# A change to a kernel

A Trainium2 kernel in raw Bass. Each change is traced through the code before it is run; then its result is given, and at the end why.

## The inputs

From the reference program:

~~~python
D_MODEL = 1024
BATCH = 1
SEQ = 256
DEPTH = 1
CHUNK = 64
CONV_WIDTH = 1024
CONV_K = 3
SSM_WIDTH = 512
SSM_GROUP = 16
SSM_GROUPS = SSM_WIDTH // SSM_GROUP
SSM_STATE = 64
DT_MIN = 1e-3
DT_MAX = 1e-1
N_BRANCHES = 2
IN_COLS = 3 * CONV_WIDTH + SSM_WIDTH + N_BRANCHES * D_MODEL
N_EXPERT_GROUPS = 4
EXPERTS_PER_GROUP = 8
N_EXPERTS = N_EXPERT_GROUPS * EXPERTS_PER_GROUP
EXPERT_FF = 512
TOP_K_INNER = 2
EPS = 1e-6
kernel_name = "hybrid_conv_s5_hiermoe_block"
_drawn_inputs = setup_inputs
def setup_inputs(seed: int = 0) -> dict:
    key = jax.random.key(seed)
    ks = jax.random.split(key, 24)
    f32 = jnp.float32
    nrm = lambda k, shape, scale: jax.random.normal(k, shape, f32) * scale
    L_, D = DEPTH, D_MODEL
    G, N, H = SSM_GROUPS, SSM_STATE, SSM_GROUP
    return {
        "x": nrm(ks[0], (BATCH, SEQ, D), 1.0),
        "norm_mix": 1.0 + nrm(ks[1], (L_, D), 0.01),
        "w_in": nrm(ks[2], (L_, D, IN_COLS), D ** -0.5),
        "conv_w": nrm(ks[3], (L_, CONV_K, 1, CONV_WIDTH), CONV_K ** -0.5),
        "conv_b": nrm(ks[4], (L_, CONV_WIDTH), 0.01),
        "w_conv_out": nrm(ks[5], (L_, CONV_WIDTH, D), CONV_WIDTH ** -0.5),
        "ssm_a_re": -0.5 + nrm(ks[6], (L_, G, N), 0.01),
        "ssm_a_im": jnp.pi * jnp.arange(N, dtype=f32)[None, None, :] + nrm(ks[7], (L_, G, N), 0.01),
        "ssm_log_dt": jax.random.uniform(ks[8], (L_, G), f32, math.log(DT_MIN), math.log(DT_MAX)),
        "ssm_b_re": nrm(ks[9], (L_, G, N, H), (2 * H) ** -0.5),
        "ssm_b_im": nrm(ks[10], (L_, G, N, H), (2 * H) ** -0.5),
        "ssm_c_re": nrm(ks[11], (L_, G, H, N), (2 * N) ** -0.5),
        "ssm_c_im": nrm(ks[12], (L_, G, H, N), (2 * N) ** -0.5),
        "ssm_d": nrm(ks[13], (L_, SSM_WIDTH), 1.0),
        "w_glu_a": nrm(ks[14], (L_, SSM_WIDTH, D), SSM_WIDTH ** -0.5),
        "w_glu_b": nrm(ks[15], (L_, SSM_WIDTH, D), SSM_WIDTH ** -0.5),
        "gate_bias": nrm(ks[16], (L_, N_BRANCHES, D), 0.01),
        "w_o": nrm(ks[17], (L_, D, D), D ** -0.5),
        "norm_ffn": 1.0 + nrm(ks[18], (L_, D), 0.01),
        "w_route_group": nrm(ks[19], (L_, D, N_EXPERT_GROUPS), D ** -0.5),
        "b_route_group": nrm(ks[20], (L_, N_EXPERT_GROUPS), 0.01),
        "w_route_expert": nrm(ks[21], (L_, D, N_EXPERTS), D ** -0.5),
        "b_route_expert": nrm(ks[22], (L_, N_EXPERTS), 0.01),
        "w_gate": nrm(jax.random.fold_in(ks[23], 0), (L_, N_EXPERTS, D, EXPERT_FF), D ** -0.5),
        "w_up": nrm(jax.random.fold_in(ks[23], 1), (L_, N_EXPERTS, D, EXPERT_FF), D ** -0.5),
        "w_down": nrm(jax.random.fold_in(ks[23], 2), (L_, N_EXPERTS, EXPERT_FF, D), EXPERT_FF ** -0.5),
        "norm_final": 1.0 + nrm(jax.random.fold_in(ks[23], 3), (D,), 0.01),
    }
def setup_inputs(seed=0):
    import zlib
    import numpy as np
    out = dict(_drawn_inputs(seed))
    spreads = {}
    factors = {'conv_b': 3.541,
     'ssm_a_re': 64.0,
     'ssm_log_dt': 16.452,
     'ssm_b_re': 25.32,
     'ssm_b_im': 17.075,
     'ssm_c_im': 12.059,
     'gate_bias': 8.0,
     'norm_ffn': 2.712,
     'b_route_group': 3.612,
     'b_route_expert': 8.0,
     'norm_final': 34.49,
     'ssm_a_im': 4.196,
     'ssm_c_re': 8.0}
    for name, (base, spread) in spreads.items():
        noise = np.random.default_rng([zlib.crc32(name.encode()), seed]).standard_normal(out[name].shape)
        drawn = base * np.exp(spread * noise) if base else spread * noise
        out[name] = __import__('jax').numpy.asarray(drawn.astype(out[name].dtype))
    for name, factor in factors.items():
        out[name] = (out[name] * factor).astype(out[name].dtype)
    return out
~~~

## The kernel

This version passes the check below. Parts that the changes do not touch are left out, as marked.

~~~python
from contextlib import ExitStack
import concourse.bass as bass
from concourse import mybir
D = 1024
T = 256
P = 128
KD = D // P
TB = T // P
SSM = 512
YB = SSM // P
GROUPS, STATE, GH = 32, 64, 16
ST = GROUPS * STATE // P
NEG, EG, NE = 4, 8, 32
# ... lines 14 to 21 left out
PACKS = NE // PACK
PACK_UNITS = 12
ROUND_UNITS = PACKS * PACK_UNITS
BODY_PACKS = 2
# ... lines 26 to 36 left out
R_GMIX, R_CONVW, R_CONVB, R_GATEB, R_SSMD, R_ARE, R_AIM, N_ROWS = 0, 8, 32, 40, 56, 60, 76, 92
EVEN_BANKS, ODD_BANKS = (0, 1, 4, 5), (2, 3, 6, 7)
N_MAIN = 48
S5_LAG = 2
def mixer_schedule():
    order, step = [], 0
    for g in range(N_MAIN):
        order.append(("main", g))
        if g >= 4 and g % 2 == 0 and step < ST + S5_LAG:
            order.append(("s5", step))
            step += 1
    while step < ST + S5_LAG:
# ... lines 49 to 51 left out
def block_kernel(nc, x_in, norm_mix, w_in, conv_w, conv_b, w_conv_out, a_re, a_im, log_dt, b_re, b_im,
# ... lines 53 to 61 left out
    with ctx:
        def sb(name, shape, dt=f32):
            return ctx.enter_context(nc.sbuf_tensor(name, shape, dt))
        def sem(name):
            return ctx.enter_context(nc.semaphore(name))
        ring = sb("ring", [P, RING, UNIT])
        hT = sb("hT", [P, KD, T])
        mixed = sb("mixed", [P, KD, T])
        rows = sb("rows", [N_ROWS, P])
        cols = sb("cols", [P, 128])
        logdt_row = sb("logdt_row", [1, GROUPS])
        ident = sb("ident", [P, P])
        ones = sb("ones", [P, P])
        upper = sb("upper", [P, P])
        s5c = sb("s5c", [P, 16, ST])
        dt_t = sb("dt_t", [P, ST])
# ... lines 78 to 84 stand in the diff
        xs = sb("xs", [P, 2, T])
        v_sb = sb("v_sb", [P, 2, T + 2])
        ct = sb("ct", [P, 2, T])
        gate = sb("gate", [P, 2, T])
        stat = sb("stat", [P, 12])
        halfneg = sb("halfneg", [P, 2])
        wr = sb("wr", [P, KD, NEG + NE])
        br = sb("br", [P, NEG + NE])
        rs = sb("rs", [P, 16, TB])
        iota = sb("iota", [P, NE])
        slot_no = sb("slot_no", [P, SLOTS])
        cnt_f = sb("cnt_f", [P, 1])
        most = sb("most", [P, 1], i32)
        def region(name, n):
            flat = sb(name, [P, n])
# ... lines 100 to 107 left out
            return view
        x_region = region("x_region", TB * D)
        x_sb = x_region(0, TB, D)
        rtmp = x_region(0, 4, T)
        turned = x_region(4 * T, 2, 2, T)
# ... lines 113 to 119 stand in the diff
        btmp = z_region(512, 4, ST, GH)
        cld = z_region(1536, 2, YB, STATE)
        z_sb = z_region(0, KD, T)
        u_region = region("u_region", D)
        uT = u_region(0, YB, T)
        g_ffn = u_region(0, D)
        y_region = region("y_region", D)
        yT = y_region(0, YB, T)
        g_fin = y_region(0, D)
        bt_region = region("bt_region", YB * 2 * P)
        BT = bt_region(0, YB, 2, P)
        rt = bt_region(0, TB, 12, NE)
        ct_region = region("ct_region", 2 * YB * P)
        CT = ct_region(0, 2, YB, P)
        sel = ct_region(0, TB, PACK, SLOTS)
        wsel = ct_region(256, TB, PACK, SLOTS)
        member = ct_region(512, TB, NE)
        weight = ct_region(576, TB, NE)
        rank = ct_region(640, TB, NE)
# ... lines 139 to 141 left out
        xT = rot_region(0, KD, P)
# ... lines 143 to 147 left out
        bank = [ctx.enter_context(nc.psum_tensor(f"bank{i}", [P, 512], f32)) for i in range(8)]
# ... lines 149 to 155 left out
        ffn_in = sem("ffn_in")
        fin_in = sem("fin_in")
# ... lines 158 to 161 left out
        sumsq = sem("sumsq")
        meansq = sem("meansq")
        rstd = sem("rstd")
# ... lines 165 to 188 left out
        s_ready = sem("s_ready")
        q_used = sem("q_used")
# ... lines 191 to 199 left out
        ga_used = sem("ga_used")
        gb_psum = sem("gb_psum")
        gb_ready = sem("gb_ready")
        glu_psum = sem("glu_psum")
        glu_sig = sem("glu_sig")
# ... lines 205 to 210 stand in the diff
        expin_ready = sem("expin_ready")
        exp_ready = sem("exp_ready")
        member_ready = sem("member_ready")
        rank_psum = sem("rank_psum")
        most_ready = sem("most_ready")
# ... lines 216 to 224 left out
        act_ready = sem("act_ready")
        actT_psum = sem("actT_psum")
        actT_ready = sem("actT_ready")
        down_psum = sem("down_psum")
        y_act = sem("y_act")
# ... lines 230 to 236 stand in the diff
        def mix_loaded(eng, u):
            eng.wait_ge(loaded[u % RING], 16 * (u // RING + 1))
        def w8(u):
            return mix_slot(u).rearrange("p (k n) -> p k n", k=KD)
        def w4(u):
            return mix_slot(u).rearrange("p (k n) -> p k n", k=4)
# ... lines 243 to 248 stand in the diff
            def in_cols(c0):
                return w_in[0].rearrange("(k p) n -> p k n", p=P)[:, :, c0:c0 + 512]
            xbc = [in_cols(part * D + half * 512) for half in range(2) for part in range(3)]
            co = w_conv_out[0].rearrange("(k p) n -> p k n", p=P)
            wo = w_o[0].rearrange("(k p) n -> p k n", p=P)
# ... lines 254 to 258 left out
            for r, n, src in ((R_GMIX, KD, norm_mix[0]), (R_CONVW, 3 * KD, conv_w[0].rearrange("a b c -> (a b c)")),
                              (R_CONVB, KD, conv_b[0]), (R_GATEB, 2 * KD, gate_bias[0].rearrange("a c -> (a c)")),
                              (R_SSMD, YB, ssm_d[0]), (R_ARE, ST, a_re[0].rearrange("g n -> (g n)")),
                              (R_AIM, ST, a_im[0].rearrange("g n -> (g n)"))):
                sp.dma_start(rows[r:r + n, :], src.rearrange("(r c) -> r c", c=P)).then_inc(rows_in, 16)
            sp.dma_start(logdt_row[:], log_dt[0:1, :]).then_inc(rows_in, 16)
            for u, src in enumerate(sources):
                if u == 1:
                    for i, part in enumerate((b_re, b_im)):
                        sp.dma_start(bld[:, i], part[0].rearrange("(t g) n h -> (g n) t h", g=2)).then_inc(b_in, 16)
                    for i, part in enumerate((c_re, c_im)):
                        sp.dma_start(cld[:, i], part[0].rearrange("(b g) h n -> (g h) b n", g=8)).then_inc(c_in, 16)
                if u == 5:
                    sp.dma_start(wr[:, :, 0:NEG], w_rg[0].rearrange("(p k) n -> p k n", p=P)).then_inc(route_in, 16)
                    sp.dma_start(wr[:, :, NEG:], w_re[0].rearrange("(p k) n -> p k n", p=P)).then_inc(route_in, 16)
                    sp.dma_start(br[:, 0:NEG], b_rg.to_broadcast([P, NEG])).then_inc(route_in, 16)
                    sp.dma_start(br[:, NEG:], b_re_.to_broadcast([P, NE])).then_inc(route_in, 16)
                if u >= RING:
                    sp.wait_ge(units_used, u - RING + 1)
                sp.dma_start(mix_slot(u).rearrange("p (k n) -> p k n", k=src.shape[1]), src).then_inc(loaded[u % RING], 16)
# ... lines 279 to 281 left out
            def load_round(used_base):
                with sp.Fori(0, BODIES) as it:
                    for v in range(BODY_UNITS):
                        pk, w = v // PACK_UNITS, v % PACK_UNITS
                        slot = (MIX_UNITS + v) % RING
                        first = it * (BODY_PACKS * PACK) + pk * PACK
                        sp.wait_ge(units_used, used_base + it * BODY_UNITS + (v + MIX_UNITS - RING + 1))
# ... lines 289 to 293 left out
                        sp.dma_start(ring[:, slot, :].rearrange("p (e n) -> p e n", e=PACK), src)\
                            .then_inc(loaded[slot], 16)
            load_round(0)
            sp.wait_ge(most_ready, 1)
            most_r = sp.value_load(most[0:1, 0:1], min_val=0, max_val=T)
# ... lines 299 to 306 stand in the diff
        def _(pool):
            steps = [0]
            def link(ins):
                steps[0] += 1
                ins.then_inc(pool_step, 1)
# ... lines 312 to 318 stand in the diff
            nc.gpsimd.memset(lowT[:, 1], 0.0)
            nc.gpsimd.memset(highT[:, 1], 0.0)
            nc.gpsimd.memset(lowT[:, 0], 1.0)
            nc.gpsimd.memset(highT[:, 0], 1.0)
            link(nc.gpsimd.memset(ident[:], 0.0))
            nc.gpsimd.affine_select(out=ident[:], in_=ident[:], compare_op=ALU.not_equal, fill=1.0, base=0,
# ... lines 325 to 327 left out
            nc.gpsimd.iota(iota[:], pattern=[[1, NE]], base=0, channel_multiplier=0,
# ... lines 329 to 333 left out
            nc.gpsimd.tensor_tensor(stat[:, 4:6], stat[:, 2:4], halfneg[:], ALU.pow).then_inc(rstd, 1)
# ... lines 335 to 339 left out
            def rotations(b):
# ... lines 341 to 346 left out
                nc.gpsimd.tensor_tensor(o[0], lo[0], hi[0], ALU.mult)
                link(nc.gpsimd.tensor_tensor(tmp, lo[1], hi[1], ALU.mult))
                link(nc.gpsimd.tensor_tensor(o[0], o[0], tmp, ALU.subtract))
                nc.gpsimd.tensor_tensor(o[1], lo[0], hi[1], ALU.mult)
                link(nc.gpsimd.tensor_tensor(tmp, lo[1], hi[0], ALU.mult))
# ... lines 352 to 367 stand in the diff
        @block.scalar
        def _(act):
            steps = [0]
            def link(ins):
                steps[0] += 1
                ins.then_inc(act_step, 1)
                act.wait_ge(act_step, steps[0])
            for b in range(TB):
                act.dma_start(x_sb[:, b, :], x_in[0, b * P:(b + 1) * P, :]).then_inc(x_in_s[b], 16)
            for b in range(TB):
                act.wait_ge(x_in_s[b], 16)
                if b:
                    act.wait_ge(sumsq, b)
                nc.scalar.activation(sq, x_sb[:, b, :], ACT.Square, accum_out=stat[:, b:b + 1]).then_inc(sumsq, 1)
            act.wait_ge(cols_psum, 1)
            nc.scalar.activation(cols[:, 0:N_ROWS], bank[0][:, 0:N_ROWS], ACT.Copy).then_inc(cols_ready, 1)
            for g in range(2):
                ins = nc.scalar.activation(s5c[64 * g:64 * g + 64, 0, :],
                                           bank[0][64 * g:64 * g + 64, 128 + g:128 + GROUPS:2], ACT.Copy)
            ins.then_inc(cols_ready, 1)
            act.wait_ge(cols_ready, 2)
            for k in EVEN_BANKS:
                act.wait_ge(hT_psum, k - k % 2 + 2)
                nc.scalar.activation(hT[:, k, :], psum_half(8 + k), ACT.Copy,
                                     scale=cols[:, R_GMIX + k:R_GMIX + k + 1]).then_inc(hT_act, 1)
            act.wait_ge(angle_ready, 1)
            nc.scalar.activation(s5c[:, 5, :], s5c[:, 4, :], ACT.Sin)
            nc.scalar.activation(s5c[:, 6, :], s5c[:, 4, :], ACT.Sin, scale=0.5).then_inc(sines_ready, 1)
            for n in range(YB):
                act.wait_ge(u_psum, n - n % 2 + 2)
                nc.scalar.activation(uT[:, n, :], psum_half(4 + n), ACT.Copy).then_inc(u_ready, 1)
            act.wait_ge(bt_psum, 1)
            for i in range(2):
                ins = nc.scalar.activation(BT[:, :, i, :], bank[4 + i][:].rearrange("p (b n) -> p b n", b=YB), ACT.Copy)
            ins.then_inc(bt_ready, 1)
            def main(g):
                if g < 24:
                    j = g // 3
                    if g % 3 == 0:
# ... lines 407 to 409 left out
                        nc.scalar.activation(xs[:, j % 2, :], bank[2 * (j % 2)][:, 0:T], ACT.Copy).then_inc(xs_ready, 1)
                elif g < 32:
                    n = g - 24
                    act.wait_ge(ya_psum, n + 1)
                    nc.scalar.activation(mixed[:, n, :], bank[n % 4][:, 0:T], ACT.Copy).then_inc(ya_ready, 1)
# ... lines 415 to 421 left out
                else:
                    n = g - 40
                    act.wait_ge(gb_psum, n + 1)
                    nc.scalar.activation(z_sb[:, n, :], bank[n % 4][:, 0:T], ACT.Sigmoid,
                                         bias=cols[:, R_GATEB + KD + n:R_GATEB + KD + n + 1]).then_inc(gb_ready, 1)
# ... lines 427 to 434 left out
            act.wait_ge(s_ready, ST)
            act.wait_ge(rot_ready, YB)
            for b in range(TB):
                act.dma_start(x_sb[:, b, :], x_in[0, b * P:(b + 1) * P, :]).then_inc(x_in_s[b], 16)
            gelu(YB - 1)
            act.dma_start(g_ffn, norm_ffn.to_broadcast([P, D])).then_inc(ffn_in, 16)
            for n in range(KD):
# ... lines 442 to 445 left out
            act.wait_ge(glu_psum, 2 * KD)
            act.dma_start(g_fin, norm_final.unsqueeze(0).to_broadcast([P, D])).then_inc(fin_in, 16)
            for b in range(TB):
                act.wait_ge(x2_ready, 2 * (b + 1))
                act.wait_ge(sumsq, 2 + b)
                nc.scalar.activation(sq, x_sb[:, b, :], ACT.Square, accum_out=stat[:, b:b + 1]).then_inc(sumsq, 1)
# ... lines 452 to 457 stand in the diff
                    ins = nc.scalar.activation(rt[:, :, 1, 0:NEG], rt[:, :, 0, 0:NEG], ACT.Exp)
                else:
                    ins = nc.scalar.activation(rs[:, 9, :], rs[:, 8, :], ACT.Exp)
                ins.then_inc(exp_ready, 1)
            act.wait_ge(most_ready, 1)
            most_r = act.value_load(most[0:1, 0:1], min_val=0, max_val=T)
            with act.Fori(0, ROUNDS) as rnd:
                with act.If(most_r > rnd * SLOTS):
                    with act.Fori(0, BODIES) as it:
                        for pk in range(BODY_PACKS):
                            done = rnd * PACKS + it * BODY_PACKS + (pk + 1)
                            act.wait_ge(gather_psum, done)
                            nc.scalar.activation(xT[:, 0:4, :], bank[6][:].rearrange("p (k s) -> p k s", k=4),
                                                 ACT.Copy).then_inc(xT_act, 1)
                            act.wait_ge(wselT_psum, done)
                            nc.scalar.activation(wselT, bank[5][:, 0:TB * P].rearrange("p (b t) -> p b t", b=TB),
                                                 ACT.Copy).then_inc(wselT_ready, 1)
                            act.wait_ge(up_psum, done)
                            nc.scalar.activation(silu, bank[4][:], ACT.Silu).then_inc(silu_ready, 1)
                            act.wait_ge(actT_psum, done)
                            nc.scalar.activation(actT, bank[4][:].rearrange("p (c s) -> p c s", c=KF),
                                                 ACT.Copy).then_inc(actT_ready, 1)
                            act.wait_ge(down_psum, done)
# ... lines 481 to 490 stand in the diff
            def link(ins):
                steps[0] += 1
                ins.then_inc(dve_step, 1)
                dve.wait_ge(dve_step, steps[0])
            V = nc.vector
            def mean_square():
                V.tensor_scalar(stat[:, 2:4], stat[:, 0:2], 1.0 / D, EPS, ALU.mult, ALU.add).then_inc(meansq, 1)
            dve.wait_ge(sumsq, 2)
            mean_square()
            dve.wait_ge(rstd, 1)
            xn = mixed[:].rearrange("p k t -> p (k t)").rearrange("p (b d) -> p b d", b=TB)
            for b in range(TB):
                V.tensor_scalar(xn[:, b, :], x_sb[:, b, :], stat[:, 4 + b:5 + b], None, ALU.mult).then_inc(xn_ready, 1)
# ... lines 504 to 510 left out
            link(V.tensor_scalar(c(7), c(3), 1.0 / TWO_PI, ROUNDER, ALU.mult, ALU.add))
            link(V.tensor_scalar(c(7), c(7), ROUNDER, None, ALU.subtract))
            for part in (PI_HI, PI_MID, PI_LO):
                link(V.scalar_tensor_tensor(c(3), c(7), -part, c(3), ALU.mult, ALU.add))
# ... lines 515 to 522 left out
            link(V.tensor_scalar(par[:, 0:1], par[:, 1:2], -1.0, 1.0, ALU.mult, ALU.add))
# ... lines 524 to 530 left out
            link(V.tensor_tensor(c(8), c(8), c(9), ALU.add))
# ... lines 532 to 534 left out
            link(V.tensor_scalar(c(6), c(6), -2.0, 1.0, ALU.mult, ALU.add))
            dve.wait_ge(rho_ready, 1)
            link(V.tensor_tensor(c(10), c(2), c(6), ALU.mult))
            link(V.tensor_scalar(c(10), c(10), 1.0, None, ALU.subtract))
# ... lines 539 to 541 left out
            link(V.tensor_tensor(c(12), c(12), c(13), ALU.add))
# ... lines 543 to 545 left out
            link(V.tensor_tensor(c(12), c(12), c(13), ALU.subtract))
# ... lines 547 to 554 left out
            for g in range(2):
                h = slice(64 * g, 64 * g + 64)
                V.tensor_tensor(zb[h, 0, :, GH * g:GH * g + GH], btmp[h, 0], btmp[h, 1], ALU.subtract)
                ins = V.tensor_tensor(zb[h, 1, :, GH * g:GH * g + GH], btmp[h, 2], btmp[h, 3], ALU.add)
# ... lines 559 to 561 left out
            for tbl, first in ((lowT, None), (highT, lowT)):
# ... lines 563 to 565 left out
                else:
# ... lines 567 to 570 left out
                    link(V.tensor_tensor(power(0, 1, tbl), ptmp[:, 0, :, 0:1], ptmp[:, 1, :, 0:1], ALU.subtract))
                n = 1
                while n < 16:
                    if n > 1:
# ... lines 575 to 578 left out
                        link(V.tensor_tensor(power(0, n, tbl), ptmp[:, 0, :, 0:1], ptmp[:, 1, :, 0:1], ALU.subtract))
# ... lines 580 to 586 left out
                        link(V.tensor_tensor(tbl[:, 0, :, n + 1:2 * n], t0, t1, ALU.subtract))
                        V.tensor_tensor(t0, lo_r, pi, ALU.mult)
                        link(V.tensor_tensor(t1, lo_i, pr, ALU.mult))
                        link(V.tensor_tensor(tbl[:, 1, :, n + 1:2 * n], t0, t1, ALU.add))
# ... lines 591 to 593 left out
            for i, (src, scale) in enumerate(((6, 1.0), (7, -1.0))):
                ins = V.tensor_scalar(CT[:, i], bank[src][:].rearrange("p (b n) -> p b n", b=YB), scale, None, ALU.mult)
            ins.then_inc(ct_ready, 1)
            def conv(j):
                s = j % 2
                w = [cols[:, R_CONVW + KD * i + j:R_CONVW + KD * i + j + 1] for i in range(3)]
# ... lines 600 to 602 left out
                link(V.tensor_scalar(ct[:, 0, :], v_sb[:, s, 2:T + 2], w[2], cols[:, R_CONVB + j:R_CONVB + j + 1],
                                     ALU.mult, ALU.add))
                link(V.scalar_tensor_tensor(ct[:, 1, :], v_sb[:, s, 1:T + 1], w[1], ct[:, 0, :], ALU.mult, ALU.add))
                link(V.scalar_tensor_tensor(ct[:, 0, :], v_sb[:, s, 0:T], w[0], ct[:, 1, :], ALU.mult, ALU.add))
                V.tensor_tensor(z_sb[:, j, :], bank[2 * s + 1][:, 0:T], ct[:, 0, :], ALU.mult).then_inc(z_ready, 1)
                dve.wait_ge(z_ready, j + 1)
            def s5_step(t):
# ... lines 610 to 615 left out
                cos2, sin2 = (w.unsqueeze(1).to_broadcast([P, 2, T]) for w in (cos, sin))
                V.tensor_tensor(turned[:, 0], bu, cos2, ALU.mult)
                V.tensor_tensor(turned[:, 1], bu, sin2, ALU.mult).then_inc(bu_used, 1)
                dve.wait_ge(bu_used, t + 1)
                zin, zst = turned[:, 0], turned[:, 1]
                V.tensor_tensor(zin[:, 0, :], turned[:, 0, 0, :], turned[:, 1, 1, :], ALU.add)
                link(V.tensor_tensor(zin[:, 1, :], turned[:, 0, 1, :], turned[:, 1, 0, :], ALU.subtract))
                rho = s5c[:, 2, t:t + 1].to_broadcast([P, T])
# ... lines 624 to 632 stand in the diff
                    V.tensor_copy(par[:, 0:1], par[:, 1:2]).then_inc(rot_used, 1)
                    dve.wait_ge(rot_used, b + 1)
            def y_pre(b):
                dve.wait_ge(q_used, 4 * b + 4)
                V.scalar_tensor_tensor(yT[:, b, :], uT[:, b, :], cols[:, R_SSMD + b:R_SSMD + b + 1],
                                       bank[6 + b % 2][:, 0:T], ALU.mult, ALU.add).then_inc(ypre_ready, 1)
# ... lines 639 to 653 left out
            dve.wait_ge(gb_ready, KD)
            dve.wait_ge(ga_used, KD)
            for n in range(KD):
                dve.wait_ge(glu_sig, n + 1)
                dve.wait_ge(glu_psum, 2 * n + 2)
                link(V.tensor_tensor(xs[:, 0, :], bank[2 * (n % 2) + 1][:, 0:T], gate[:, n % 2, :], ALU.mult))
# ... lines 660 to 680 stand in the diff
            def per_token(ap, n):
                return ap.unsqueeze(2).to_broadcast([P, TB, n])
            def over_tokens(ap, n):
                return ap.unsqueeze(1).to_broadcast([P, TB, n])
            def rcol(i, n=NE):
                return rt[:, :, i, 0:n]
            def first_match(hot, values, best, n, tmp):
                link(V.tensor_tensor(tmp, values, per_token(best, n), ALU.is_equal))
                link(V.scalar_tensor_tensor(tmp, tmp, -64.0, over_tokens(iota[:, 0:n], n), ALU.mult, ALU.add))
                link(V.tensor_reduce(rs[:, 15, :], tmp, AX.X, ALU.min))
                link(V.tensor_tensor(hot, tmp, per_token(rs[:, 15, :], n), ALU.is_equal))
# ... lines 692 to 699 stand in the diff
            link(V.tensor_scalar(rcol(5, NEG), rcol(4, NEG), -MASKED, MASKED, ALU.mult, ALU.add))
            for b in range(TB):
                ins = V.tensor_tensor(rt[:, b, 6, :].rearrange("p (g e) -> p g e", g=NEG),
                                      rt[:, b, 3, :].rearrange("p (g e) -> p g e", g=NEG),
                                      rt[:, b, 5, 0:NEG].unsqueeze(2).to_broadcast([P, NEG, EG]), ALU.add)
            link(ins)
            link(V.tensor_reduce(rs[:, 1, :], rcol(6), AX.X, ALU.max))
            first_match(rcol(7), rcol(6), rs[:, 1, :], NE, rcol(9))
            link(V.scalar_tensor_tensor(rcol(6), rcol(7), 3.0 * MASKED, rcol(6), ALU.mult, ALU.add))
            link(V.tensor_reduce(rs[:, 2, :], rcol(6), AX.X, ALU.max))
            V.tensor_tensor(rs[:, 8, :], rs[:, 2, :], rs[:, 1, :], ALU.subtract).then_inc(expin_ready, 1)
            first_match(rcol(8), rcol(6), rs[:, 2, :], NE, rcol(9))
            V.tensor_tensor(member, rcol(7), rcol(8), ALU.add).then_inc(member_ready, 1)
            dve.wait_ge(exp_ready, 2)
            V.tensor_scalar(rs[:, 10, :], rs[:, 9, :], 1.0, None, ALU.add)
            link(V.tensor_reduce(rs[:, 11, :], rcol(1, NEG), AX.X, ALU.add))
# ... lines 716 to 718 left out
            V.tensor_tensor(rcol(9), rcol(7), per_token(rs[:, 13, :], NE), ALU.mult)
            link(V.tensor_tensor(rcol(10), rcol(8), per_token(rs[:, 14, :], NE), ALU.mult))
            V.tensor_tensor(weight, rcol(9), rcol(10), ALU.add)
            link(V.tensor_scalar(rcol(11), member, -UNSELECTED, UNSELECTED, ALU.mult, ALU.add))
            dve.wait_ge(rank_psum, 1)
            link(V.tensor_reduce(cnt_f[:], bank[5][:, 2 * NE:3 * NE], AX.X, ALU.max))
            V.tensor_copy(most[:], cnt_f[:]).then_inc(most_ready, 1)
            link(V.tensor_tensor(rank, rcol(11), bank[5][:, 0:2 * NE].rearrange("p (b n) -> p b n", b=TB), ALU.add))
            dve.wait_ge(most_ready, 1)
            most_r = dve.value_load(most[0:1, 0:1], min_val=0, max_val=T)
            with dve.Fori(0, ROUNDS) as rnd:
                with dve.If(most_r > rnd * SLOTS):
                    with dve.Fori(0, BODIES) as it:
                        for pk in range(BODY_PACKS):
                            done = rnd * PACKS + it * BODY_PACKS + (pk + 1)
                            first = it * (BODY_PACKS * PACK) + pk * PACK
# ... lines 735 to 739 left out
                            dve.wait_ge(sel_ready, done)
# ... lines 741 to 743 left out
                            dve.wait_ge(gather_psum, done)
                            V.tensor_copy(xT[:, 4:8, :], bank[7][:].rearrange("p (k s) -> p k s", k=4)).then_inc(xT_dve, 1)
                            dve.wait_ge(silu_ready, done)
                            dve.wait_ge(up_psum, done)
                            V.tensor_tensor(act_sb.rearrange("p c q -> p q c"),
                                            silu.rearrange("p (q c) -> p q c", c=KF),
                                            bank[5][:].rearrange("p (q c) -> p q c", c=KF), ALU.mult).then_inc(act_ready, 1)
# ... lines 751 to 766 stand in the diff
            pe.wait_ge(consts, 1)
            pe.wait_ge(rows_in, 16 * 8)
            nc.tensor.transpose(bank[0][:, 0:N_ROWS], rows[:], ident[0:N_ROWS, 0:N_ROWS])
            MM(bank[0][:, 128:128 + GROUPS], ones[0:1, :], logdt_row[:], start=True, stop=True).then_inc(cols_psum, 1)
            xn = mixed[:].rearrange("p k t -> p (k t)").rearrange("p (b d) -> p b d", b=TB)
            for b in range(TB):
                pe.wait_ge(xn_ready, b + 1)
                for k in range(KD):
                    ins = nc.tensor.transpose(psum_half(8 + k)[:, b * P:(b + 1) * P], xn[:, b, k * P:(k + 1) * P], ident[:])
                    if b == TB - 1:
                        ins.then_inc(hT_psum, 1)
            pe.wait_ge(hT_act, KD // 2)
            pe.wait_ge(hT_dve, KD // 2)
            def project(dst, w, n, rhs, done, kn=KD):
                for k in range(kn):
                    ins = MM(dst, w[:, k, n * P:(n + 1) * P], rhs[:, k, :], start=k == 0, stop=k == kn - 1)
                return ins.then_inc(done, 1)
# ... lines 784 to 788 left out
            for i in range(2):
                for b in range(YB):
                    ins = nc.tensor.transpose(bank[4 + i][:, b * P:(b + 1) * P],
                                              zb[:, i, 4 * b:4 * b + 4, :].rearrange("p t h -> p (t h)"), ident[:])
            ins.then_inc(bt_psum, 1)
            pe.wait_ge(zc_ready, 1)
            for i in range(2):
                for b in range(YB):
                    ins = nc.tensor.transpose(bank[6 + i][:, b * P:(b + 1) * P],
                                              zc[:, i, b].rearrange("p g n -> p (g n)"), ident[:])
            ins.then_inc(bt_psum, 1)
            def main(g):
# ... lines 801 to 813 left out
                elif g < 32:
                    n = g - 24
                    if n == 0:
                        pe.wait_ge(z_ready, KD)
# ... lines 818 to 840 left out
            def s5(t):
                if t < ST and t % 2 == 0:
# ... lines 843 to 846 left out
                    if t >= 2:
                        pe.wait_ge(bu_used, t)
                    for i in range(2):
                        for n in range(2):
                            r = slice(32 * (q + n), 32 * (q + n) + 32)
# ... lines 852 to 870 stand in the diff
                pe.wait_ge(mixed_ready, k + 1)
                mix_loaded(pe, U_WO + k // 4)
                for b in range(TB):
# ... lines 874 to 881 stand in the diff
                if n >= 2:
                    pe.wait_ge(mixed_ready, n - 1)
                for i, unit in enumerate((U_GLUB, U_GLUA)):
                    mix_loaded(pe, unit)
                    project(bank[2 * (n % 2) + i][:, 0:T], w4(unit), n, yT, glu_psum, YB)
                if n == KD - 1:
                    pe.wait_ge(glu_psum, 2 * KD)
                    pe.sem_inc(units_used, 3)
# ... lines 890 to 903 stand in the diff
                        ins.then_inc(h2T_psum, 1)
            pe.wait_ge(hT_act, KD)
            pe.wait_ge(hT_dve, KD)
            pe.wait_ge(route_in, 64)
            for b in range(TB):
                n = NEG + NE
                for k in range(KD):
                    ins = MM(bank[4][:, b * n:(b + 1) * n], hT[:, k, b * P:(b + 1) * P], wr[:, k, :],
                             start=k == 0, stop=k == KD - 1)
            ins.then_inc(logits_psum, 1)
            pe.wait_ge(member_ready, 1)
            MM(bank[5][:, 0:NE], upper[:], member[:, 0, :], start=True, stop=True)
            MM(bank[5][:, NE:2 * NE], ones[:], member[:, 0, :], start=True, stop=False)
            MM(bank[5][:, NE:2 * NE], upper[:], member[:, 1, :], start=False, stop=True)
            MM(bank[5][:, 2 * NE:3 * NE], ones[:], member[:, 0, :], start=True, stop=False)
            MM(bank[5][:, 2 * NE:3 * NE], ones[:], member[:, 1, :], start=False, stop=True).then_inc(rank_psum, 1)
            pe.wait_ge(most_ready, 1)
            most_r = pe.value_load(most[0:1, 0:1], min_val=0, max_val=T)
            with pe.Fori(0, ROUNDS) as rnd:
                with pe.If(most_r > rnd * SLOTS):
                    with pe.Fori(0, BODIES) as it:
                        for pk in range(BODY_PACKS):
                            done = rnd * PACKS + it * BODY_PACKS + (pk + 1)
                            def unit(w):
                                u = MIX_UNITS + pk * PACK_UNITS + w
                                fills = rnd * (ROUND_UNITS // RING) + it * (BODY_UNITS // RING) + (u // RING + 1)
# ... lines 930 to 935 stand in the diff
                                             sel[:, b].rearrange("p e s -> p (e s)"), start=b == 0, stop=b == TB - 1)
                            ins.then_inc(gather_psum, 1)
                            pe.wait_ge(wsel_ready, done)
                            for b in range(TB):
                                ins = nc.tensor.transpose(bank[5][:, b * P:(b + 1) * P],
                                                          wsel[:, b].rearrange("p e s -> p (e s)"), ident[:])
                            ins.then_inc(wselT_psum, 1)
                            pe.wait_ge(xT_act, done)
                            pe.wait_ge(xT_dve, done)
                            pe.wait_ge(wselT_ready, done)
                            for w in range(8):
                                wt = unit(w)
                                for kk in range(2):
                                    k = 2 * (w // 2) + kk
                                    for e in range(PACK):
                                        q = slice(SLOTS * e, SLOTS * e + SLOTS)
                                        ins = MM(bank[4 + w % 2][q, :], xT[:, k, q], wt[:, e, 512 * kk:512 * kk + 512],
                                                 start=k == 0, stop=k == KD - 1)
# ... lines 954 to 957 left out
                            pe.wait_ge(up_psum, done)
                            pe.sem_inc(units_used, 1)
                            pe.wait_ge(act_ready, done)
                            for c in range(KF):
                                ins = nc.tensor.transpose(bank[4][:, c * P:(c + 1) * P], act_sb[:, c, :], ident[:])
                            ins.then_inc(actT_psum, 1)
                            pe.wait_ge(actT_ready, done)
                            for c in range(KF):
                                wt = unit(8 + c)
                                for e in range(PACK):
                                    q = slice(SLOTS * e, SLOTS * e + SLOTS)
                                    for h in range(2):
                                        ins = MM(bank[6 + h][q, :], actT[:, c, q], wt[:, e, 512 * h:512 * h + 512],
# ... lines 971 to 974 left out
                                    ins.then_inc(down_psum, 1)
                            pe.wait_ge(down_psum, done)
                            pe.sem_inc(units_used, 1)
                            pe.wait_ge(y_act, done)
                            pe.wait_ge(y_dve, done)
# ... lines 980 to 989 stand in the diff
        "w_down", "norm_final"]
def kernel(**inputs):
    import numpy as np
    import concourse.bacc as bacc
# ... lines 994 to 1004 left out
~~~

## The check

Each version is built for the chip and then run in the instruction-level simulator with its race detector on. The run must end, and the outputs must be finite and agree with the reference within bounds. A version can fail by a data race, a semaphore race, a deadlock, NaN or inf, wrong values, a read of memory that it has not written, or a refusal by the build. The simulator fills memory that was never written with NaN and refuses most reads of bytes that still belong to an earlier tile.

## Change 1, to the kernel above

~~~diff
--- before.py
+++ after.py
@@ -78,7 +78,7 @@
         eul = sb("eul", [P, ST])
         par_i = sb("par_i", [P, 1], i32)
         par = sb("par", [P, 2])
-        zeros = sb("zeros", [P, 512], mybir.dt.bfloat16)
+        sprod = sb("sprod", [P, 2, 2, T])
         lowT = sb("lowT", [P, 2, ST, 16])
         highT = sb("highT", [P, 2, ST, 16])
         ptmp = sb("ptmp", [P, 2, ST, 8])
@@ -113,7 +113,7 @@
         h2_region = region("h2_region", TB * D)
         zb = h2_region(0, 2, ST, 2 * GH)
         zc = h2_region(D, 2, YB, 2, STATE)
-        q_sb = h2_region(0, 2, 2, 2, T)
+        s_sb = h2_region(0, 4, 2, T)
         h2 = h2_region(0, TB, KD, P)
         z_region = region("z_region", KD * T)
         bld = z_region(0, 2, ST, GH)
@@ -205,6 +205,8 @@
         mixed_ready = sem("mixed_ready")
         wo_psum = sem("wo_psum")
         x2_ready = sem("x2_ready")
+        xg_dve = sem("xg_dve")
+        xg_pool = sem("xg_pool")
         h2_ready = sem("h2_ready")
         h2T_psum = sem("h2T_psum")
         logits_psum = sem("logits_psum")
@@ -230,7 +232,9 @@
         y_dve = sem("y_dve")
         slots_moved = sem("slots_moved")
         moe_psum = sem("moe_psum")
-        out_ready = sem("out_ready")
+        fg_ready = sem("fg_ready")
+        out_act = sem("out_act")
+        out_dve = sem("out_dve")
         stored = sem("stored")
         def mix_slot(u):
             return ring[:, u % RING, :]
@@ -243,6 +247,11 @@
         U_U, U_XBC, U_CO, U_GA, U_GB, U_GLUB, U_GLUA, U_WO = 0, 1, 7, 9, 11, 13, 14, 15
         def psum_half(i):
             return bank[i // 2][:, (i % 2) * T:(i % 2) * T + T]
+        def scaled_half(b, h):
+            half = slice(512 * h, 512 * h + 512)
+            return (h2[:, b, :, 64 * h:64 * h + 64].rearrange("p k q -> p q k"),
+                    x_sb[:, b, half].rearrange("p (q k) -> p q k", k=KD),
+                    g_ffn[:, half].rearrange("p (q k) -> p q k", k=KD))
         block = ctx.enter_context(nc.Block())
         @block.sync
         def _(sp):
@@ -299,8 +308,8 @@
             with sp.Fori(1, ROUNDS) as rnd:
                 with sp.If(most_r > rnd * SLOTS):
                     load_round(rnd * ROUND_UNITS)
-            for b in range(TB):
-                sp.wait_ge(out_ready, b + 1)
+            for b, done in ((1, out_dve), (0, out_act)):
+                sp.wait_ge(done, 1)
                 sp.dma_start(out[0, b * P:(b + 1) * P, :], x_sb[:, b, :]).then_inc(stored, 16)
             sp.wait_ge(stored, 16 * TB)
         @block.gpsimd
@@ -312,7 +321,6 @@
                 pool.wait_ge(pool_step, steps[0])
             nc.gpsimd.memset(halfneg[:], -0.5)
             nc.gpsimd.memset(eul[:], EULER)
-            nc.gpsimd.memset(zeros[:], 0.0)
             nc.gpsimd.memset(ones[:], 1.0)
             nc.gpsimd.memset(zb, 0.0)
             nc.gpsimd.memset(v_sb[:], 0.0)
@@ -352,16 +360,20 @@
                 nc.gpsimd.tensor_tensor(o[1], o[1], tmp, ALU.add).then_inc(rot_ready, 1)
                 pool.wait_ge(rot_ready, b + 1)
             def state_sums(t):
-                q = q_sb[:, t % 2]
+                s, sp = s_sb[:, t % 4], sprod[:, t % 2]
                 pool.wait_ge(q_ready, t + 1)
-                nc.gpsimd.tensor_tensor(q[:, 0, 0, :], q[:, 0, 0, :], q[:, 1, 1, :], ALU.subtract)
-                nc.gpsimd.tensor_tensor(q[:, 0, 1, :], q[:, 0, 1, :], q[:, 1, 0, :], ALU.add).then_inc(s_ready, 1)
+                nc.gpsimd.tensor_tensor(s[:, 0, :], s[:, 0, :], sp[:, 1, :], ALU.subtract)
+                nc.gpsimd.tensor_tensor(s[:, 1, :], s[:, 1, :], sp[:, 0, :], ALU.add).then_inc(s_ready, 1)
             rotations(0)
             rotations(1)
             for t in range(ST):
                 state_sums(t)
                 if t % 4 == 3 and t // 4 + 2 < YB:
                     rotations(t // 4 + 2)
+            pool.wait_ge(ffn_in, 16)
+            for b in range(TB):
+                pool.wait_ge(x2_ready, 2 * b + 1)
+                nc.gpsimd.tensor_tensor(*scaled_half(b, 0), ALU.mult).then_inc(xg_pool, 1)
             for n in range(2):
                 pool.wait_ge(meansq, 2 + n)
                 nc.gpsimd.tensor_tensor(stat[:, 4:6], stat[:, 2:4], halfneg[:], ALU.pow).then_inc(rstd, 1)
@@ -452,6 +464,9 @@
             for k in EVEN_BANKS:
                 act.wait_ge(h2T_psum, k - k % 2 + 2)
                 nc.scalar.activation(hT[:, k, :], psum_half(8 + k), ACT.Copy).then_inc(hT_act, 1)
+            act.wait_ge(rstd, 2)
+            for b in range(TB):
+                nc.scalar.activation(h2[:, b], h2[:, b], ACT.Copy, scale=stat[:, 4 + b:5 + b]).then_inc(h2_ready, 1)
             for n in range(2):
                 act.wait_ge(expin_ready, n + 1)
                 if n == 0:
@@ -481,10 +496,15 @@
                             nc.scalar.activation(y_sb[:, 0:512], bank[6][:], ACT.Copy).then_inc(y_act, 1)
             act.wait_ge(moe_psum, 1)
             for b in range(TB):
-                act.wait_ge(sumsq, 4 + 2 * b)
                 for h in range(2):
-                    nc.scalar.activation(h2[:, b, 4 * h:4 * h + 4, :].rearrange("p k n -> p (k n)"), bank[2 * b + h][:],
-                                         ACT.Square, accum_out=stat[:, 6 + 2 * b + h:7 + 2 * b + h]).then_inc(sumsq, 1)
+                    i = 2 * b + h
+                    if b == 1:
+                        act.wait_ge(fg_ready, h + 1)
+                    nc.scalar.activation(h2[:, b, 4 * h:4 * h + 4, :].rearrange("p k n -> p (k n)"), bank[i][:],
+                                         ACT.Square, accum_out=stat[:, 6 + i:7 + i]).then_inc(sumsq, 1)
+            act.wait_ge(rstd, 3)
+            act.wait_ge(fg_ready, 4)
+            nc.scalar.activation(x_sb[:, 0, :], x_sb[:, 0, :], ACT.Copy, scale=stat[:, 4:5]).then_inc(out_act, 1)
         @block.vector
         def _(dve):
             steps = [0]
@@ -624,9 +644,11 @@
                 V.tensor_tensor_scan(zst[:, 0, :], rho, zin[:, 0, :], 0.0, ALU.mult, ALU.add)
                 link(V.tensor_tensor_scan(zst[:, 1, :], rho, zin[:, 1, :], 0.0, ALU.mult, ALU.add))
                 if t >= 2:
-                    dve.wait_ge(q_used, t - 1)
-                V.tensor_tensor(q_sb[:, t % 2, 0], zst, cos2, ALU.mult)
-                ins = V.tensor_tensor(q_sb[:, t % 2, 1], zst, sin2, ALU.mult)
+                    dve.wait_ge(s_ready, t - 1)
+                if t >= 4:
+                    dve.wait_ge(q_used, t - t % 2 - 2)
+                V.tensor_tensor(s_sb[:, t % 4], zst, cos2, ALU.mult)
+                ins = V.tensor_tensor(sprod[:, t % 2], zst, sin2, ALU.mult)
                 ins.then_inc(q_ready, 1)
                 dve.wait_ge(q_ready, t + 1)
                 if q == 3:
@@ -660,21 +682,17 @@
                 link(V.tensor_tensor(xs[:, 1, :], xs[:, 0, :], z_sb[:, n, :], ALU.mult))
                 V.tensor_tensor(mixed[:, n, :], mixed[:, n, :], xs[:, 1, :], ALU.add).then_inc(mixed_ready, 1)
                 dve.wait_ge(mixed_ready, n + 1)
-            dve.wait_ge(wo_psum, 1)
+            dve.wait_ge(ffn_in, 16)
             for b in range(TB):
                 dve.wait_ge(x_in_s[b], 32)
                 for h in range(2):
                     xs_h = x_sb[:, b, 512 * h:512 * h + 512]
+                    dve.wait_ge(wo_psum, 2 * b + h + 1)
                     V.tensor_tensor(xs_h, bank[4 + 2 * b + h][:], xs_h, ALU.add).then_inc(x2_ready, 1)
+                dve.wait_ge(x2_ready, 2 * b + 2)
+                V.tensor_tensor(*scaled_half(b, 1), ALU.mult).then_inc(xg_dve, 1)
             dve.wait_ge(sumsq, 4)
             mean_square()
-            dve.wait_ge(rstd, 2)
-            dve.wait_ge(ffn_in, 16)
-            for b in range(TB):
-                V.scalar_tensor_tensor(h2[:, b].rearrange("p k q -> p q k"),
-                                       x_sb[:, b, :].rearrange("p (q k) -> p q k", k=KD), stat[:, 4 + b:5 + b],
-                                       g_ffn.rearrange("p (q k) -> p q k", k=KD), ALU.mult, ALU.mult)\
-                    .then_inc(h2_ready, 1)
             for k in ODD_BANKS:
                 dve.wait_ge(h2T_psum, k - k % 2 + 2)
                 V.tensor_copy(hT[:, k, :], psum_half(8 + k)).then_inc(hT_dve, 1)
@@ -692,8 +710,12 @@
             dve.wait_ge(logits_psum, 1)
             dve.wait_ge(route_in, 64)
             logits = bank[4][:, 0:TB * (NEG + NE)].rearrange("p (b n) -> p b n", b=TB)
-            V.tensor_tensor(rcol(2, NEG), logits[:, :, 0:NEG], over_tokens(br[:, 0:NEG], NEG), ALU.add)
-            link(V.tensor_tensor(rcol(3), logits[:, :, NEG:], over_tokens(br[:, NEG:], NE), ALU.add))
+            dve.wait_ge(rstd, 2)
+            for b in range(TB):
+                r = stat[:, 4 + b:5 + b]
+                V.scalar_tensor_tensor(rt[:, b, 2, 0:NEG], logits[:, b, 0:NEG], r, br[:, 0:NEG], ALU.mult, ALU.add)
+                ins = V.scalar_tensor_tensor(rt[:, b, 3, :], logits[:, b, NEG:], r, br[:, NEG:], ALU.mult, ALU.add)
+            link(ins)
             link(V.tensor_reduce(rs[:, 0, :], rcol(2, NEG), AX.X, ALU.max))
             V.tensor_tensor(rcol(0, NEG), rcol(2, NEG), per_token(rs[:, 0, :], NEG), ALU.subtract).then_inc(expin_ready, 1)
             first_match(rcol(4, NEG), rcol(2, NEG), rs[:, 0, :], NEG, rcol(5, NEG))
@@ -751,16 +773,18 @@
                             dve.wait_ge(down_psum, done)
                             V.tensor_copy(y_sb[:, 512:D], bank[7][:]).then_inc(y_dve, 1)
                     V.tensor_scalar(slot_no[:], slot_no[:], float(SLOTS), None, ALU.add).then_inc(slots_moved, 1)
+            dve.wait_ge(moe_psum, 1)
+            dve.wait_ge(fin_in, 16)
+            for n, (b, h) in enumerate(((1, 0), (1, 1), (0, 0), (0, 1))):
+                if b == 0:
+                    dve.wait_ge(sumsq, 4 + h + 1)
+                half = slice(512 * h, 512 * h + 512)
+                V.tensor_tensor(x_sb[:, b, half], bank[2 * b + h][:], g_fin[:, half], ALU.mult).then_inc(fg_ready, 1)
             dve.wait_ge(sumsq, 8)
             link(V.tensor_tensor(stat[:, 0:2], stat[:, 6:10:2], stat[:, 7:11:2], ALU.add))
             mean_square()
             dve.wait_ge(rstd, 3)
-            dve.wait_ge(fin_in, 16)
-            for b in range(TB):
-                for h in range(2):
-                    ins = V.scalar_tensor_tensor(x_sb[:, b, 512 * h:512 * h + 512], bank[2 * b + h][:],
-                                                 stat[:, 4 + b:5 + b], g_fin[:, 512 * h:512 * h + 512], ALU.mult, ALU.mult)
-                ins.then_inc(out_ready, 1)
+            V.tensor_scalar(x_sb[:, 1, :], x_sb[:, 1, :], stat[:, 5:6], None, ALU.mult).then_inc(out_dve, 1)
         @block.tensor
         def _(pe):
             MM = nc.tensor.matmul
@@ -852,19 +876,20 @@
                             ins = MM(bank[4 + n][:, i * T:(i + 1) * T], BT[r, b, i, :], uT[r, b, :],
                                      start=True, stop=True)
                     ins.then_inc(bu_psum, 2)
-                if t >= S5_LAG:
-                    t -= S5_LAG
+                if t > S5_LAG and t % 2:
+                    t -= S5_LAG + 1
                     b, q = t // 4, t % 4
                     if t == 0:
                         pe.wait_ge(ct_ready, 1)
                     if q == 0 and b >= 2:
                         pe.wait_ge(ypre_ready, b - 1)
-                    pe.wait_ge(s_ready, t + 1)
-                    c = slice(32 * q, 32 * q + 32)
-                    y = bank[6 + b % 2][c, 0:T]
+                    pe.wait_ge(s_ready, t + 2)
                     for i in range(2):
-                        ins = MM(y, CT[:, i, b, c], q_sb[:, t % 2, 0, i, :], start=i == 0, stop=i == 1)
-                    ins.then_inc(q_used, 1)
+                        for n in range(2):
+                            c = slice(32 * (q + n), 32 * (q + n) + 32)
+                            ins = MM(bank[6 + b % 2][c, 0:T], CT[:, i, b, c], s_sb[:, (t + n) % 4, i, :],
+                                     start=i == 0, stop=i == 1)
+                    ins.then_inc(q_used, 2)
             for what, n in SCHEDULE:
                 main(n) if what == "main" else s5(n)
             def project_out(k):
@@ -874,8 +899,8 @@
                     for h in range(2):
                         ins = MM(bank[4 + 2 * b + h][:], mixed[:, k, b * P:(b + 1) * P],
                                  w4(U_WO + k // 4)[:, k % 4, 512 * h:512 * h + 512], start=k == 0, stop=k == KD - 1)
-                if k == KD - 1:
-                    ins.then_inc(wo_psum, 1)
+                        if k == KD - 1:
+                            ins.then_inc(wo_psum, 1)
             pe.wait_ge(y_ready, YB)
             pe.wait_ge(gb_ready, KD)
             for n in range(KD):
@@ -890,14 +915,15 @@
                 if n >= 1:
                     project_out(n - 1)
             project_out(KD - 1)
-            pe.wait_ge(wo_psum, 1)
+            pe.wait_ge(wo_psum, 2 * TB)
             pe.sem_inc(units_used, 1)
             for b in range(TB):
                 for h in range(2):
                     pe.wait_ge(x2_ready, 2 * b + h + 1)
-                    MM(bank[2 * b + h][:], ident[:], x_sb[:, b, 512 * h:512 * h + 512], start=True, stop=False)
-            for b in range(TB):
-                pe.wait_ge(h2_ready, b + 1)
+                    MM(bank[2 * b + h][:], ident[:], x_sb[:, b, 512 * h:512 * h + 512], start=True, stop=True)
+            for b in range(TB):
+                pe.wait_ge(xg_pool, b + 1)
+                pe.wait_ge(xg_dve, b + 1)
                 for k in range(KD):
                     ins = nc.tensor.transpose(psum_half(8 + k)[:, b * P:(b + 1) * P], h2[:, b, k, :], ident[:])
                     if b == TB - 1:
@@ -930,6 +956,8 @@
                                 pe.wait_ge(loaded[u % RING], fills * 16)
                                 return ring[:, u % RING, :].rearrange("p (e n) -> p e n", e=PACK)
                             pe.wait_ge(sel_ready, done)
+                            if pk == 0:
+                                pe.wait_ge(h2_ready, TB)
                             for k in range(KD):
                                 for b in range(TB):
                                     ins = MM(bank[6 + k // 4][:, (k % 4) * P:(k % 4 + 1) * P], h2[:, b, k, :],
@@ -980,10 +1008,8 @@
                             for b in range(TB):
                                 for h in range(2):
                                     MM(bank[2 * b + h][:], wselT[:, b, :], y_sb[:, 512 * h:512 * h + 512],
-                                       start=False, stop=False)
-            for i in range(4):
-                ins = MM(bank[i][:], zeros[:, 0:P], zeros[:], start=False, stop=True)
-            ins.then_inc(moe_psum, 1)
+                                       start=False, stop=True, skip_group_check=True)
+            MM(bank[4][:, 0:4], ident[:], ident[:, 0:4], start=True, stop=True).then_inc(moe_psum, 1)
 _INS = ["x", "norm_mix", "w_in", "conv_w", "conv_b", "w_conv_out", "ssm_a_re", "ssm_a_im", "ssm_log_dt",
         "ssm_b_re", "ssm_b_im", "ssm_c_re", "ssm_c_im", "ssm_d", "w_glu_a", "w_glu_b", "gate_bias", "w_o",
         "norm_ffn", "w_route_group", "b_route_group", "w_route_expert", "b_route_expert", "w_gate", "w_up",
~~~

### Trace

**Step 1. Inventory.**
- `zeros` becomes `sprod [P,2,2,T]`, and `q_sb` becomes `s_sb = h2_region(0,4,2,T)`.
- New semaphores are `xg_dve`, `xg_pool`, `fg_ready`, `out_act` and `out_dve`. `out_ready` goes.
- `scaled_half(b,h)` gives views of `h2`, `x_sb` and `g_ffn`.
- SP stores row block 1 on `out_dve`, then block 0 on `out_act`.
- Pool loses the `zeros` memset, `state_sums` works on `s` and `sp`, and Pool scales half 0 of `h2`.
- ACT scales `h2` in place by `stat[:, 4+b]`. Its tail squares banks 0 to 3 and scales block 0.
- DVE: the S5 waits change, `x2` waits per half, half 1 is scaled, logits are multiplied by rstd, and the tail is reordered.
- PE: the S5 output is paired, `wo_psum` counts to 4, transposes wait on `xg_*`, gathers wait on `h2_ready`, and a dummy MM raises `moe_psum`.

**Step 2. Shapes.** `s_sb` holds 4·2·256 = 2048 elements, and `h2_region` has TB·D = 2048, so it fits. `sprod` takes 4 KiB per partition against the 1 KiB of `zeros`. The growth is small, and the total cannot be formed because `RING` and `UNIT` are left out. In `scaled_half`, d = 8q+k and half h covers q from 64h to 64h+63. The views are each [P,64,8], and they agree with `w_rg[0].rearrange("(p k) n -> p k n", p=P)`.

**Step 3. S5 ring.** Can DVE overwrite a slot PE still needs? At t=4, slot 0 waits `q_used >= 4-0-2 = 2`. PE raises 2 at step 3, where t becomes 0 and both 0 and 1 are consumed. At t=5 the wait is 2, at t=6 it is 4, and at t=15 it is 12, which covers t=11. `sprod[t%2]` is guarded by `s_ready >= t-1`, meaning Pool has finished t-2. Steps 3, 5, ..., 17 give t = 0, 2, ..., 14, so all sixteen are consumed.

Can it stall? Step 3 needs `s_ready` 2, which comes from DVE steps 0 and 1, and these wait on no `q_used`. `y_pre(b)` needs 4b+4, met at step 4b+5. At t=8, PE step 11 waits `ypre_ready` 1, which needs `q_used` 4 from step 5. There is no cycle in the printed lines.

The values hold: zr·cos − zi·sin uses `sp[:,1]`, and zi·cos + zr·sin uses `sp[:,0]`. The interleaved groups for n=0 and n=1 sit in different 32-partition quadrants, and the Trainium skill's PSUM page says groups in different quadrants of one bank are independent.

**Step 4. x2 and the scaled product.** DVE raises `x2_ready` to 1 and 2 for b=0, then 3 and 4 for b=1. Pool waits 1 and 3 before reading half 0 of each block. DVE waits 2 and 4 before half 1. `g_ffn` is covered by `ffn_in` 16 on both engines, and the two write disjoint columns of `h2`. Old `s_sb` readers on PE precede `wo_psum`, which DVE awaits.

Do the b=0 transposes overwrite banks 6 and 7 while DVE still reads them for b=1? PE first runs the identity MMs, whose last wait is `pe.wait_ge(x2_ready, 4)`, so those reads are done.

**Step 5. The new in-place scaling of h2.** PE reads `h2` in `nc.tensor.transpose(psum_half(8 + k)[...], h2[:, b, k, :], ident[:])`. It runs k = 0 to 7 for b=0, then for b=1, and only b=1 raises `h2T_psum`: k=0 gives 1, and k=7 gives 8.

ACT now writes all of `h2[:, 0]` and `h2[:, 1]`. What has ACT awaited by then? `EVEN_BANKS` is (0, 1, 4, 5), and the wait is `h2T_psum, k - k % 2 + 2`, which yields 2, 2, 6, 6. So ACT knows that six transposes of b=1 have finished, k=0 to k=5. Transposes k=6 and k=7 of b=1 are counts 7 and 8, and ACT awaits neither. The b=0 reads are all earlier on PE and are covered.

Could `act.wait_ge(rstd, 2)` carry the missing order? `rstd` 2 comes from Pool after `meansq` 2. DVE raises that in `mean_square()` after `sumsq` 4, and this stands before DVE's own `ODD_BANKS` loop, which is where 8 is awaited. Pool's earlier work is the `xg_pool` products, which precede the transposes. So neither Pool nor DVE has seen counts 7 or 8 when `rstd` 2 is raised.

The hunk is contiguous: the loop, the `rstd` wait, and the two activations, with `expin_ready` only afterwards. No line is left out between them.

**Step 6. Is that overlap real in bytes?** The second activation writes `h2[:, 1]`, which is k=0 to 7 and 128 columns each. PE's reads of `h2[:, 1, 6, :]` and `h2[:, 1, 7, :]` lie inside it. One is a read on PE and the other a write on ACT, with separate instruction streams that, by the Trainium skill's architecture page, synchronize only through semaphores. ACT spends four copies and one block scaling first, which makes a late transpose unlikely in time, but time is not an order. In the old code, DVE wrote `h2` before the transposes, and no one rewrote it until `moe_psum`, so the gap was harmless there.

**Step 7. Remaining places.** Logits: `scalar_tensor_tensor` takes one PSUM input, an SBUF scalar and `br`, and `rstd` 2 is awaited. Scaling after the linear product is sound.

Gathers wait `h2_ready` TB, raised by ACT before `expin_ready`, so there is no cycle.

Tail: DVE reads banks 2 and 3 while ACT squares 0 and 1. ACT's b=1 waits `fg_ready` 1 and 2, and DVE's b=0 waits `sumsq` 5 and 6, so no bank is shared and nothing loops. `stat[:, 4:6]` is rewritten only after `sumsq` 8, behind its readers.

The accumulating MMs keep `start=False`, and the `stop` flag changes nothing on the chip by the PSUM page. `skip_group_check` is a builder argument on which the Trainium skill does not say. The dummy MM writes bank 4 after `actT_ready` and reads the written `ident`.

**Step 8. Weighing.** Every other new access closes by a printed wait. The one that stays open is ACT's write of `h2[:, 1]` against the PE transposes k=6 and 7, with the awaited count 6 against the needed 8. It holds on every run, because no chain of waits supplies the order. The forecast is a data race reported by the detector. Wrong values are not expected, since those transposes should finish in time.

Verdict before the run: it fails with a data race (chance of passing: 7 in 100).

### Result

The version failed with a data race.

~~~text
RaceCondition: Single-core race (core 0)
WRITE(h2_region) without proper synchronization with prior op READ(h2_region) which is PE instruction #629, but this WRITE is only synchronized with PE instructions through #628.
Prior Instruction I-2409 :  PE Matmult out=[dt.float32@bank7_set+128:[[512, 128], [1, 128]]] in=[dt.float32@ident_set:[[128, 128], [1, 128]], dt.float32@h2_region_set+1792:[[2048, 128], [1, 128]]] start_tensor_calc=True stop_tensor_calc=True is_transpose=True tile_size=(128, 128) tile_position=(0, 0)  update:S[h2T_psum]++1
Current Instruction I-699 : ACT Activation out=[dt.float32@h2_region_set+1024:[[2048, 128], [1, 1024]]] in=[dt.float32@h2_region_set+1024:[[2048, 128], [1, 1024]], 0, dt.float32@stat_set+5:[[12, 128], [1, 1]], 0] func=ActivationFunctionType.Copy  update:S[h2_ready]++1
~~~

## Trying a fix

Step 5 found this fault. The READ at `h2_region+1792` is PE #629, the b=1 transpose of k=6; ACT's WRITE is `h2[:, 1]` at `+1024`. Its highest wait is 6, so it is synchronized through #628, k=5. The repair must supply `h2T_psum` 8 before ACT rewrites that block.

~~~diff
--- before.py
+++ after.py
@@ -465,4 +465,5 @@
                 act.wait_ge(h2T_psum, k - k % 2 + 2)
                 nc.scalar.activation(hT[:, k, :], psum_half(8 + k), ACT.Copy).then_inc(hT_act, 1)
+            act.wait_ge(h2T_psum, KD)
             act.wait_ge(rstd, 2)
             for b in range(TB):
~~~

With `KD` = 8 awaited, all transposes of both blocks precede the in-place writes, k=6 and k=7 included. PE reaches count 8 from `x2_ready`, `xg_pool` and `xg_dve` alone, none of which needs ACT's `h2_ready`, so no deadlock arises. No buffer or increment is added. The remaining risk is a fault that the first one hid, in the gathers, the moved accumulation stop or the reordered tail; the printed waits there appear to close. Chance of passing: 85 in 100.

The patched version passed the check.

The run confirms that waiting for `h2T_psum` 8 closes the race, with no second fault that the check reports; the patched version was not run on a chip. The word "alone" in the try is too strong, since PE also waits for `wo_psum` 4 before the transposes; its own matmuls raise that count ahead of `h2_ready`, so the argument against a deadlock stands. The patch cures the fault and keeps the whole change. It also holds the b=0 write for count 8, which that write did not need: it was already ordered behind its transposes by count 2, so only the b=1 write needed the 8. No printed line shows another place to mend.

## Why change 1 failed

The rule that decides the case is in the Trainium skill's architecture page: engines run in parallel and synchronize only through semaphores, and unsynced access to the same memory is a real hazard. A write in place must therefore come after every read of the old bytes.

Before the change, DVE wrote `h2` ahead of PE's transposes, which waited on `h2_ready`, and ACT next wrote it after `moe_psum`. On a chip the unordered write could give a transpose already scaled data; whether its timing ever does is not run.

The trace in hindsight. Step 5 decided it, by setting the awaited 6 against the needed 8 and ruling out `rstd` as a carrier. Step 6 placed the overlap in block b=1, and the message bears both out for k=6; the k=7 half follows from the code alone. Step 8's "Every other new access closes by a printed wait" is too wide: any wait of DVE behind PE's reads of `zb` and `zc`, whose bytes `s_sb` takes, stands in left-out lines. Step 2 could not form the space total, and step 7 left `skip_group_check` open. The patched version keeps the S5 ring, the tail order and that argument, so the check accepts them in the simulator together. The remark that the overlap is unlikely in time is an estimate, not run.

To carry over. When a change makes an engine rewrite in place a buffer another engine still reads, count the reads its waits cover: an engine that drains only its share of the banks may have awaited fewer reads than the buffer has.
